# A change to a kernel

A Trainium2 kernel in Tile. Each change is traced through the code before it is run; then its result is given, and at the end why.

## The inputs

From the reference program:

~~~python
D_MODEL = 1024
BATCH = 1
SEQ = 512
DEPTH = 2
GRID_W = 64
CTX_LEN = 256
EXPAND = 2
D_INNER = EXPAND * D_MODEL
HG_HEAD_DIM = 128
HG_HEADS = D_INNER // HG_HEAD_DIM
HG_STREAMS = 5
FT_GROUPS = 8
FT_GROUP_DIM = D_INNER // FT_GROUPS
CHUNK = 64
N_MIXERS = 2
N_HGRN = (DEPTH + 1) // 2
N_FOURIER = DEPTH // 2
EPS = 1e-6
kernel_name = "hgrn2_fnet_interleaved_prefix_dit"
_drawn_inputs = setup_inputs
def setup_inputs(seed: int = 0) -> dict:
    key = jax.random.key(seed)
    ks = jax.random.split(key, 14)
    D, E = D_MODEL, D_INNER
    nrm = jax.random.normal
    return {
        'x': nrm(ks[0], (BATCH, SEQ, D), jnp.float32),
        'c': nrm(ks[1], (BATCH, D), jnp.float32),
        'ctx': nrm(ks[2], (BATCH, CTX_LEN, D), jnp.float32),
        'c_ctx': nrm(ks[3], (D,), jnp.float32),
        'ada_w': nrm(ks[4], (DEPTH, D, 3 * D), jnp.float32) * (0.5 * D ** -0.5),
        'ada_b': nrm(ks[5], (DEPTH, 3 * D), jnp.float32) * 0.01,
        'norm_g': 1.0 + 0.05 * nrm(ks[6], (DEPTH, D), jnp.float32),
        'hg_w_in': nrm(ks[7], (N_HGRN, D, HG_STREAMS * E), jnp.float32) * D ** -0.5,
        'hg_lb_logits': 0.5 * nrm(ks[8], (N_HGRN + 1, 2, E), jnp.float32),
        'hg_norm_g': 1.0 + 0.05 * nrm(ks[9], (N_HGRN, HG_HEAD_DIM), jnp.float32),
        'hg_w_out': nrm(ks[10], (N_HGRN, E, D), jnp.float32) * E ** -0.5,
        'ft_w_in': nrm(ks[11], (N_FOURIER, D, 2 * E), jnp.float32) * D ** -0.5,
        'ft_w_out': nrm(ks[12], (N_FOURIER, E, D), jnp.float32) * E ** -0.5,
        'final_g': 1.0 + 0.05 * nrm(ks[13], (D,), jnp.float32),
    }
def setup_inputs(seed=0):
    import zlib
    import numpy as np
    out = dict(_drawn_inputs(seed))
    spreads = {}
    factors = {'ctx': 8.0,
     'c_ctx': 8.0,
     'ada_b': 5.662,
     'norm_g': 3.503,
     'hg_lb_logits': 7.273,
     'hg_norm_g': 5.146}
    for name, (base, spread) in spreads.items():
        noise = np.random.default_rng([zlib.crc32(name.encode()), seed]).standard_normal(out[name].shape)
        drawn = base * np.exp(spread * noise) if base else spread * noise
        out[name] = __import__('jax').numpy.asarray(drawn.astype(out[name].dtype))
    for name, factor in factors.items():
        out[name] = (out[name] * factor).astype(out[name].dtype)
    return out
~~~

## The kernel

This version passes the check below. Parts that the changes do not touch are left out, as marked.

~~~python
from contextlib import ExitStack
import concourse.bass as bass
import concourse.tile as tile
from concourse import mybir
from concourse._compat import with_exitstack
F32 = mybir.dt.float32
F32R = mybir.dt.float32r
U8 = mybir.dt.uint8
AF = mybir.ActivationFunctionType
ALU = mybir.AluOpType
PSUM = bass.MemoryType.PSUM
P = 128
D = 1024
KT = D // P
T = 512
NT = T // P
TC = 256
NTC = TC // P
NH = 16
NG = 8
NF = 258
EPS = 1e-6
def view(t, off, dims):
    return bass.AP(t.tensor, t.offset + off, [t.ap[0]] + dims)
@with_exitstack
def hgrn_fourier_kernel(ctx: ExitStack, tc: tile.TileContext, a):
# ... lines 27 to 35 stand in the diff
    def psP(name):
        return psum("P", 4, name)
    def psG(name):
        return psum("G", 2, name)
    def psM(name):
        return psum("M", 2, name)
    def split(hi, lo, src):
        s.activation(hi, src, AF.Copy)
        v.tensor_tensor(out=lo, in0=src, in1=hi.bitcast(F32), op=ALU.subtract)
    class Weights:
        def __init__(self, specs):
            self.specs, self.raw, self.parts = specs, [], []
        def loaded(self, n):
# ... lines 49 to 54 stand in the diff
        def halves(self, n):
            while len(self.parts) <= min(n, len(self.specs) - 1):
# ... lines 57 to 64 stand in the diff
                src = self.raw[j]
                if fold is not None:
                    src = fold(self, j)
# ... lines 68 to 74 stand in the diff
        pe.matmul(out, lh, rh, start=first, stop=False)
        pe.matmul(out, lh, rl, start=False, stop=False)
        pe.matmul(out, ll, rh, start=False, stop=last)
    st_start = ExitStack()
    p0 = st_start.enter_context(tc.tile_pool(name="p0", bufs=1))
    ident = pc.tile([P, P], F32, name="ident")
    nc.sync.dma_start(out=ident, in_=a["ident"])
    vrow = p0.tile([P, P], F32, name="vrow")
    nc.sync.dma_start(out=vrow[:65, :], in_=a["vecs"])
    lrow = p0.tile([32, 2, P], F32, name="lrow")
    nc.sync.dma_start(out=lrow, in_=a["lbl"].rearrange("l r c -> r l c"))
    xs = p0.tile([P, NT + NTC, D], F32, name="xs")
    wa = {}
    def ada_load(d):
        wa[d] = []
# ... lines 90 to 96 stand in the diff
            wa[d].append(w)
# ... lines 98 to 109 stand in the diff
    def keep_warm(n, name):
        wp = psG(name)
        for j in range(n):
            pe.matmul(wp, ones_r, view(ones_r, 0, [[0, 4], [1, P]]), start=True, stop=True)
    keep_warm(4, "warm0")
    vp = psM("vp")
    pe.transpose(vp[:, :65], vrow[:65, :], ident[:65, :65])
    vcol = pc.tile([P, 65], F32, name="vcol")
    v.tensor_copy(vcol, vp[:, :65])
    bp1 = pc.tile([P, 32], F32, name="bp1")
    v.tensor_scalar(out=bp1, in0=vcol[:, 16:48], scalar1=1.0, scalar2=None, op0=ALU.add)
    ngc = vcol[:, 64:65]
    lmx = p0.tile([32, P], F32, name="lmx")
# ... lines 123 to 137 left out
    v.tensor_tensor(out=lmx, in0=le[:, 0, :], in1=le[:, 1, :], op=ALU.add)
    v.reciprocal(lmx, lmx)
    v.tensor_tensor(out=lmx, in0=le[:, 0, :], in1=lmx, op=ALU.mult)
    lbc = pc.tile([P, 32], F32, name="lbc")
    omlb = pc.tile([P, 32], F32, name="omlb")
    def lower_bounds():
        lp = psM("lp")
        pe.transpose(lp[:, :32], lmx, ident[:32, :32])
        v.tensor_copy(lbc, lp[:, :32])
        v.tensor_scalar(out=omlb, in0=lbc, scalar1=-1.0, scalar2=1.0, op0=ALU.mult, op1=ALU.add)
    def rstd_of(ss, n, width, pool, name):
        r = pool.tile([P, n], F32, tag=f"rs{width}", name=f"rstd_{name}", bufs=4)
# ... lines 150 to 171 stand in the diff
    mcol = {}
    def ada_mm(d):
        rp = psM(f"rp{d}")
        for k in range(KT):
            j = 32 * (k % 4)
            pe.matmul(rp[j:j + 32, :256], spad[:, k, :], wa[d][k // 4][:, k % 4, :], start=(k < 4), stop=(k >= 4))
        row = p0.tile([P, 256], F32, tag="row", name=f"row{d}", bufs=2)
        s.activation(row, rp[:, :256], AF.Copy)
        mcol[d] = row
    def ada_cols(d):
# ... lines 182 to 184 left out
        v.tensor_scalar(out=acol[:, d, :], in0=mp[:, 2:4], scalar1=bp1[:, 8 + d:9 + d],
                        scalar2=vcol[:, 48 + d:49 + d], op0=ALU.add, op1=ALU.mult)
        v.tensor_scalar(out=bcol[:, d, :], in0=mp[:, 0:2], scalar1=vcol[:, 16 + d:17 + d], scalar2=None, op0=ALU.add)
    turned = {}
    def turn(d, e):
        n0, n1 = ((0, NT), (NT, NT + NTC))[e]
        tp = turned[d, e] = psG(f"tp{d}_{e}")
        for n in range(n0, n1):
            pe.transpose(tp[:, (n - n0) * P:(n - n0 + 1) * P], xs[:, n, d * P:(d + 1) * P], ident)
    def modulate(d, e):
        n0, n1, th, tl = ((0, NT, *hlat), (NT, NT + NTC, *hctx))[e]
# ... lines 196 to 220 stand in the diff
        spec(("o0", 1, k), a["hg_wout"][k], [P, D])
    def fold_sum(w, j):
        w.loaded(j + 1)
        eo = ph.tile([P, KT, P], F32, tag="hc11", name=f"eo{j}")
        v.tensor_tensor(out=eo, in0=w.raw[j], in1=w.raw[j + 1], op=ALU.add)
        return eo
    def fold_diff(w, j):
        eo = ph.tile([P, KT, P], F32, tag="hc11", name=f"eo{j}")
        v.tensor_tensor(out=eo, in0=w.raw[j - 1], in1=w.raw[j], op=ALU.subtract)
# ... lines 230 to 234 left out
    for gr in range(NG):
        spec(("u", gr, 0), a["ft_w"][gr, 0], [P, KT, P], fold_sum)
        spec(("u", gr, 1), a["ft_w"][gr, 1], [P, KT, P], fold_diff)
        for j in range(max(EARLY, 2 * gr + 2), min(16, 2 * gr + 4)):
            spec(("z",) + zl[j], a["ft_w"][zl[j][0], 2 + zl[j][1]], [P, KT, P])
    def fold_gate(w, j):
        v.tensor_tensor(out=w.raw[j], in0=w.raw[j], in1=gates[1], op=ALU.mult)
        return w.raw[j]
    for k in range(16):
        spec(("o1", k), a["ft_wout"][k], [P, D], fold_gate)
    W = Weights(specs)
    FIRST = (1, 2, 0, 3)
    with tc.manual_schedule(engines={mybir.EngineType.PE, mybir.EngineType.Activation, mybir.EngineType.DVE}):
        first = {}
        def product(j, k):
# ... lines 250 to 256 stand in the diff
        W.loaded(1)
        ada_load(3)
        ada_load(4)
# ... lines 260 to 268 stand in the diff
        for n in range(NT):
            normalize(n)
        ada_mm(0)
        keep_warm(3, "warm2")
        todo = {2: [(0, 0), (1, 0)], 3: [(0, 1), (1, 1), (2, 0), (2, 1)]}
        for d in range(KT):
# ... lines 275 to 281 left out
            for j, k in todo.get(d, [(j, d - 2) for j in range(3)] if d > 3 else []):
                product(j, k)
            if d == KT - 1:
                for n in range(NT, NT + NTC):
                    square(n)
            ada_cols(d)
# ... lines 288 to 301 stand in the diff
            modulate(d, 1)
# ... lines 303 to 320 stand in the diff
    sp = st_hgrn.enter_context(tc.tile_pool(name="sp", bufs=1))
    def ada_rest():
        todo = [(j, k) for j in range(4) for k in range(KT)]
        raws = []
# ... lines 325 to 331 stand in the diff
        for j in (0, 1, 2, 3):
            acc = sp.tile([P, D], F32, tag="acc", name=f"acc{j}")
            if j in (0, 3):
# ... lines 335 to 341 stand in the diff
                    v.tensor_scalar(out=acc, in0=raw, scalar1=scol[:, 0, k:k + 1], scalar2=None, op0=ALU.mult)
# ... lines 343 to 354 stand in the diff
                    pe.matmul(q[:, d:d + 1], acc[:, d * P:(d + 1) * P], ones[:, 0:1], start=True, stop=True)
                if j == 1:
                    v.tensor_tensor(out=b1, in0=q[:, :KT], in1=vcol[:, 32:40], op=ALU.add)
# ... lines 358 to 366 stand in the diff
        vt = sp.tile([P, NT + NTC, 256], F32, tag="vt", name=f"vt{pr}", bufs=2)
        vt_of[pr] = vt
        hl = [W.get(at["v", pr, b]) for b in range(2)]
        for m in range(0, NT + NTC, 2):
            ps_ = psP(f"vps{pr}_{m}")
            for i in range(2):
                n = m + i
                (th, tl), n0 = (hlat, n) if n < NT else (hctx, n - NT)
                for k in range(KT):
                    wh, wl = hl[k // 4]
                    lh, ll = th[k][:, n0 * P:(n0 + 1) * P], tl[k][:, n0 * P:(n0 + 1) * P]
                    mm3(ps_[:, i * 256:(i + 1) * 256], lh, ll, wh[:, k % 4, :], wl[:, k % 4, :], k == 0, k == KT - 1)
                if i == 0:
                    yield None
            s.activation(vt[:, m:m + 2, :].rearrange("p a b -> p (a b)"), ps_, AF.Copy)
            yield None
    def lat_proj(ps_, wh, wl, th, tl):
        for k in range(KT):
            mm3(ps_, wh[:, k, :], wl[:, k, :], th[:, k, :], tl[:, k, :], k == 0, k == KT - 1)
# ... lines 386 to 458 stand in the diff
            sps = psM(f"s0_{i}")
            for e in range(2):
                for n in range(NTC):
                    pe.matmul(sps[:, e * P:(e + 1) * P], kct[:, e * 2 + n, :], vt[:, NT + n, vc:vc + P],
                              start=(n == 0), stop=(n == NTC - 1))
            s.activation(st[:, 0, 0, :], sps[:, :P], AF.Copy)
            s.activation(st[:, 1, NT - 1, :], sps[:, P:2 * P], AF.Copy)
        extra = {1: ctx_decay, 3: ctx_turn, 6: ctx_state}
        am = sp.tile([P, NT, P], F32, tag="am", name=f"am{i}")
        def side(h):
            kk = sp.tile([P, T], F32, tag="kk", name=f"kk{i}_{h}", bufs=2)
            s.activation(view(kk, 0, [[2 * h, T // (2 * h)], [h, 2], [1, h]]),
                         view(z4, 2 * T, [[2 * h, T // (2 * h)], [T + h, 2], [1, h]]), AF.Copy)
            return kk
        def sums(srcs):
            gp = psM(f"cs{i}")
            for e, src in enumerate(srcs):
                for j in range(4):
                    pe.matmul(gp[32 * j:32 * j + 32, e * P:(e + 1) * P], ones[:, :32],
# ... lines 478 to 494 stand in the diff
                dims = [[2 * h, 64 // h], [T + h, 2], [1, h]]
                for n in range(NT):
                    pe.matmul(gp[:, n * P:(n + 1) * P], kk[:, n * P:(n + 1) * P], view(z4, n * P, dims),
                              start=True, stop=True)
# ... lines 499 to 510 stand in the diff
                v.tensor_tensor(out=amc, in0=own, in1=own_m.unsqueeze(1).broadcast_to([P, NT, 32]), op=ALU.mult)
                v.copy_predicated(amc, near_m.unsqueeze(1).broadcast_to([P, NT, 32]), near)
# ... lines 513 to 518 stand in the diff
                    for j in range(0, P, h):
                        c = slice(j, j + h)
                        o = slice(j ^ h, (j ^ h) + h)
                        s.activation(am[c, :, o], g3[c, :, o], AF.Copy)
# ... lines 523 to 529 stand in the diff
            if lev in extra:
                extra[lev]()
            yield
        vt = vt_of[i // 2]
        kt = [sp.tile([P, 3, P], F32, tag="kk", name=f"kt{i}_{e}", bufs=2) for e in range(2)]
        for e in range(2):
            tp = psM(f"ktp{i}_{e}")
            for n in range(3):
                c0 = (n + e) * P
                pe.transpose(tp[:, n * P:(n + 1) * P], z4[:, 2 + e, c0:c0 + P], ident)
            s.activation(kt[e].rearrange("p a b -> p (a b)"), tp[:, :3 * P], AF.Copy)
        yield
        for e in range(2):
# ... lines 543 to 545 left out
            for n in (range(3) if e == 0 else range(2, -1, -1)):
                src, dst = (n, n + 1) if e == 0 else (n + 1, n)
# ... lines 548 to 551 left out
        for n in range(NT):
            o = op[:, n * P:(n + 1) * P]
            pe.matmul(o, am[:, n, :], vt[:, n, vc:vc + P], start=True, stop=False)
            pe.matmul(o, z4[:, 1, n * P:(n + 1) * P], st[:, 0, n, :], start=False, stop=False)
            pe.matmul(o, z4[:, 0, n * P:(n + 1) * P], st[:, 1, n, :], start=False, stop=True)
        os_ = sp.tile([P, NT, P], F32, tag="os", name=f"os{i}")
        oss = sp.tile([P, NT], F32, tag="oss", name=f"oss{i}", bufs=2)
        for n in range(NT):
            s.activation(os_[:, n, :], op[:, n * P:(n + 1) * P], AF.Square, accum_out=oss[:, n:n + 1])
        r = rstd_of(oss, NT, P, sp, f"o{i}")
        yield
        for n in range(NT):
            s.activation(os_[:, n, :], op[:, n * P:(n + 1) * P], AF.Copy, scale=r[:, n:n + 1])
        yield
# ... lines 566 to 585 stand in the diff
        mm3(acc_of(m, hf), y2[:, 0, cm], y2[:, 1, cm], w[0][:, c], w[1][:, c], first, last)
# ... lines 587 to 593 stand in the diff
            yield
    def out0_late():
        for k in range(LAST, 16):
            w = W.get(at["o0", 0, k])
            for r in range(2):
                y2 = y_parts(k, r)
                for m in (2 * r, 2 * r + 1):
                    for hf in range(2):
                        out0_step(k, y2, w, m, hf, r == 1 and k == LAST, r == 0 and k == 15)
            yield
        held = []
        for k in range(LAST):
            held.append((k, y_parts(k, 1), W.get(at["o0", 1, k])))
# ... lines 607 to 615 left out
        for pr in range(NH // 2):
# ... lines 617 to 629 left out
    for made in projections():
        advance()
        if made is not None:
            scans.append(made)
# ... lines 634 to 636 left out
    filler = out0_early()
    for k in range(LAST):
        advance()
        next(filler)
    while scans:
        advance()
# ... lines 643 to 649 stand in the diff
    h1h = ph.tile([P, KT, T], F32R, tag="hlh", name="h1h")
    h1l = ph.tile([P, KT, T], F32R, tag="hll", name="h1l")
    tabs, dg = [], [None] * NT
    def table(n):
        traw = pw.tile([P, 2, NF], F32, tag="wr", name=f"traw{n}")
        nc.sync.dma_start(out=traw, in_=a["tab"][:, n])
        tab = fp.tile([P, 2, 2, NF], F32R, tag=f"tb{n}", name=f"tab{n}")
        split(tab[:, :, 0, :], tab[:, :, 1, :], traw)
# ... lines 658 to 663 stand in the diff
            t = fp.tile([P, 512], F32, tag="jk", name=f"res{n}_{hf}", bufs=2)
            v.tensor_tensor(out=t, in0=acc[hf], in1=gates[0][:, c], op=ALU.mult)
            v.tensor_tensor(out=x1[:, n, c], in0=x1[:, n, c], in1=t, op=ALU.add)
    def sum_sq(dst, col, src, name):
        for hf in range(2):
            c = slice(hf * 512, hf * 512 + 512)
            jk = fp.tile([P, 512], F32, tag="jk", name=f"{name}{hf}", bufs=2)
            s.activation(jk, src[:, c], AF.Square, accum_out=dst[:, 2 * col + hf:2 * col + hf + 1])
        tot = fp.tile([P, 1], F32, tag="tot", name=f"{name}t", bufs=2)
        v.tensor_tensor(out=tot, in0=dst[:, 2 * col:2 * col + 1], in1=dst[:, 2 * col + 1:2 * col + 2], op=ALU.add)
        return rstd_of(tot, 1, D, fp, name)
    def tail0(n, acc):
        residual(n, acc)
# ... lines 677 to 682 left out
    def turn1(d, r):
        tp = (psP if r == 0 else psM)(f"h1t{d}_{r}")
# ... lines 685 to 688 left out
        h32 = fp.tile([P, 256], F32, tag="jk", name=f"h132_{d}_{r}", bufs=2)
# ... lines 690 to 697 left out
        draw = pw.tile([P, 4, P], F32, tag="wr", name="draw")
# ... lines 699 to 702 left out
    for k, _ in enumerate(out0_late()):
# ... lines 704 to 720 left out
    def z_full(key):
        wh, wl = W.get(at[("z",) + key])
# ... lines 723 to 731 left out
    early = [(zl[j], psP(f"ze{j}"), W.parts[at[("z",) + zl[j]]]) for j in range(EARLY)]
    for key, zp, wp in early:
        z_half(zp, wp, 0)
    for d in range(KT):
        turn1(d, 1)
    for key, zp, wp in early:
        z_half(zp, wp, 1)
        z_act(key, zp)
    hx = [[None] * KT for _ in range(2)]
    for d in range(KT):
        for e in range(2):
            hp = psG(f"hp{d}_{e}")
            c = slice(d * P, (d + 1) * P)
# ... lines 745 to 751 stand in the diff
                                   op0=ALU.mult, op1=ALU.subtract)
            if e == 0:
                h0 = fp.tile([P, 2], F32, tag="h0", name=f"h0_{d}", bufs=2)
                v.tensor_scalar(out=h0[:, 0:1], in0=b1[:, d:d + 1], scalar1=float(T / (T * 256.0) ** 0.5), scalar2=None, op0=ALU.mult)
                v.scalar_tensor_tensor(out=h0[:, 1:2], in0=hp[:, 0:1], scalar=a1[:, d:d + 1], in1=h0[:, 0:1],
                                       op0=ALU.mult, op1=ALU.add)
                v.tensor_copy(ht[:, 0, 0:1], h0[:, 1:2])
                v.tensor_tensor(out=ht[:, 1, 0:1], in0=h0[:, 1:2], in1=ht[:, 0, 0:1].bitcast(F32), op=ALU.subtract)
            hx[e][d] = ht
    wm = pw.tile([P, KT, NG], F32, tag="wr", name="wm")
    nc.sync.dma_start(out=wm, in_=a["ft_mid"])
    wmh = ph.tile([P, KT, P], F32R, tag="hc00", name="wmh")
# ... lines 764 to 778 left out
    for gr in range(NG):
        u2 = fp.tile([P, 2, 2, NF], F32R, tag=f"tb{2 + gr % 2}", name=f"u{gr}")
        for e in range(2):
            wh, wl = W.get(at["u", gr, e])
# ... lines 783 to 791 left out
        for sl in range(2):
            tp = psG(f"dp{gr}_{sl}")
            for e in range(2):
                mm3(tp[:, :NF], dft[:, 0, sl * 2 + e, :], dft[:, 1, sl * 2 + e, :], u2[:, e, 0, :], u2[:, e, 1, :],
                    e == 0, e == 1)
            tps.append(tp)
        y2 = fp.tile([P, 2, T], F32, tag=f"xn{gr // 2}_{gr % 2}", name=f"yf{gr}")
        for sl in range(2):
            zz = zs_of[gr, sl]
            v.tensor_tensor(out=y2[:, sl, :257], in0=tps[sl][:, :257], in1=zz[:, :257], op=ALU.mult)
# ... lines 802 to 808 stand in the diff
    held = []
    rs = {}
    def finish(m):
        for hf in range(2):
            c = slice(hf * 512, hf * 512 + 512)
            v.scalar_tensor_tensor(out=x1[:, m, c], in0=x1[:, m, c], scalar=rs[m], in1=fg[:, c],
                                   op0=ALU.mult, op1=ALU.mult)
            nc.sync.dma_start(out=a["out"][m * P:(m + 1) * P, c], in_=x1[:, m, c])
    for k in range(16):
        wh, wl = W.get(at["o1", k])
        y2 = fp.tile([P, 2, T], F32R, tag=f"tb{k % 4}", name=f"o1y{k}")
        split(y2[:, 0], y2[:, 1], yg[k // 2][:, k % 2, :])
# ... lines 821 to 837 left out
        held = []
def _layouts(x, c, ctx, c_ctx, ada_w, ada_b, norm_g, hg_w_in, hg_lb_logits, hg_norm_g, hg_w_out, ft_w_in,
# ... lines 840 to 843 left out
    x, c, ctx, c_ctx, ada_w, ada_b, norm_g, hg_w_in, hg_lb_logits, hg_norm_g, hg_w_out, ft_w_in, ft_w_out, final_g = [
# ... lines 845 to 871 left out
    for lev in range(7):
# ... lines 873 to 876 left out
    kk = np.arange(257)
# ... lines 878 to 884 left out
    for sl, lo in ((0, ia), (1, ib)):
# ... lines 886 to 891 left out
def kernel(**inputs):
# ... lines 893 to 900 left out
    got = run_bass_kernel_spmd(nc, [arrays], core_ids=[0])
    return got.results[0]["out"].reshape(1, T, D)
~~~

## The check

Each version is built for the chip and then run in the instruction-level simulator with its race detector on. The run must end, and the outputs must be finite and agree with the reference within bounds. A version can fail by a data race, a semaphore race, a deadlock, NaN or inf, wrong values, a read of memory that it has not written, or a refusal by the build. The simulator fills memory that was never written with NaN and refuses most reads of bytes that still belong to an earlier tile. Tile gives a tile its slot at its first write; tiles of one tag take their slots in the order in which the code first writes them, while other ready work may be reordered; a deadlock over slots is found when the kernel is built.

## Change 1, to the kernel above

~~~diff
--- before.py
+++ after.py
@@ -27,9 +27,11 @@
     nc = tc.nc
     v, s, g, pe = nc.vector, nc.scalar, nc.gpsimd, nc.tensor
     pc = ctx.enter_context(tc.tile_pool(name="pc", bufs=1))
-    ph = ctx.enter_context(tc.tile_pool(name="ph", bufs=1))
     pw = ctx.enter_context(tc.tile_pool(name="pw", bufs=3))
     py = ctx.enter_context(tc.tile_pool(name="py", bufs=1))
+    pd = ctx.enter_context(tc.tile_pool(name="pd", bufs=1, space=bass.MemoryType.DRAM))
+    st_h = ExitStack()
+    ph = st_h.enter_context(tc.tile_pool(name="ph", bufs=1))
     pp = ctx.enter_context(tc.tile_pool(name="pp", bufs=1, space=PSUM))
     def psum(tag, bufs, name):
         return pp.tile([P, 512], F32, tag=tag, name=name, bufs=bufs)
@@ -49,6 +51,9 @@
             while len(self.raw) <= min(n, len(self.specs) - 1):
                 src, shape, _ = self.specs[len(self.raw)]
                 j = len(self.raw)
+                if src is None:
+                    self.raw.append(None)
+                    continue
                 raw = pw.tile(shape, F32, tag="wr", name=f"wr{j}")
                 nc.sync.dma_start(out=raw, in_=src)
                 self.raw.append(raw)
@@ -57,8 +62,11 @@
                 j = len(self.parts)
                 self.loaded(j)
                 shape, fold = self.specs[j][1:]
-                if j == 3:
-                    hi, lo = (py.tile(shape, F32R, tag=f"yp{6 + b}", name=f"wz{b}") for b in range(2))
+                if j in pieces:
+                    both = pw.tile([P, 2, KT // 2, P], F32R, tag="wh" if pieces[j] % 2 else "wl", name=f"wp{j}")
+                    hi, lo = both[:, 0], both[:, 1]
+                elif j == 3:
+                    hi, lo = (p0.tile(shape, F32R, tag=f"junk{b}", name=f"wz{b}") for b in range(2))
                 else:
                     hi = pw.tile(shape, F32R, tag="wh", name=f"wh{j}")
                     lo = pw.tile(shape, F32R, tag="wl", name=f"wl{j}")
@@ -68,7 +76,7 @@
                 split(hi, lo, src)
                 self.parts.append((hi, lo))
         def get(self, n):
-            self.halves(n + 1)
+            self.halves(n + 3 if n in pieces and pieces[n] < 4 else n + 1)
             self.loaded(n + 3)
             return self.parts[n]
     def mm3(out, lh, ll, rh, rl, first, last):
@@ -90,7 +98,7 @@
         for j in range(2):
             h = KT // 2
             if d < 4:
-                w = py.tile([P, h, 256], F32, tag=f"yp{2 * d + j}", name=f"wa{d}_{j}")
+                w = ph.tile([P, h, 256], F32, tag=f"t{2 * d + j}", name=f"wa{d}_{j}")
             else:
                 w = p0.tile([P, h, 256], F32, name=f"wa{d}_{j}")
             nc.sync.dma_start(out=w, in_=a["ada_a"][d][:, j * h:(j + 1) * h, :])
@@ -98,12 +106,12 @@
     for n in range(NT):
         nc.sync.dma_start(out=xs[:, n, :], in_=a["x"][n * P:(n + 1) * P, :])
     ada_load(0)
-    masks = pc.tile([P, 7, P], U8, name="masks")
+    masks = pc.tile([P, 4, P], U8, name="masks")
     near_m = pc.tile([P, 32], U8, name="near_m")
     own_m = pc.tile([P, 32], F32, name="own_m")
     ones = pc.tile([P, 256], F32, name="ones")
     v.memset(ones, 1.0)
-    ones_r = pc.tile([P, P], F32R, name="ones_r")
+    ones_r = p0.tile([P, P], F32R, name="ones_r")
     v.tensor_copy(ones_r, ones[:, :P])
     nhalf = pc.tile([P, 8], F32, name="nhalf")
     g.memset(nhalf, -0.5)
@@ -150,22 +158,26 @@
         g.tensor_scalar(out=r, in0=ss, scalar1=1.0 / width, scalar2=EPS, op0=ALU.mult, op1=ALU.add)
         g.tensor_tensor(out=r, in0=r, in1=nhalf[:, :n], op=ALU.pow)
         return r
-    hlh = ph.tile([P, KT, T], F32R, tag="hlh", name="hlh")
-    hll = ph.tile([P, KT, T], F32R, tag="hll", name="hll")
-    hc4 = [[ph.tile([P, KT // 2, TC], F32R, tag=f"hc{b}{j}", name=f"hc{b}{j}") for j in range(2)] for b in range(2)]
-    hlat = ([hlh[:, k, :] for k in range(KT)], [hll[:, k, :] for k in range(KT)])
-    hctx = tuple([hc4[b][k // 4][:, k % 4, :] for k in range(KT)] for b in range(2))
+    N = T + TC
+    hlh = ph.tile([P, KT, N], F32R, name="hlh")
+    hll = ph.tile([P, KT, N], F32R, name="hll")
+    tiled = [t.rearrange("p k (n e c) -> p k e n c", e=2, c=P) for t in (hlh, hll)]
+    mix = [None] * 4
+    hlat = ([hlh[:, k, :T] for k in range(KT)], [hll[:, k, :T] for k in range(KT)])
+    hctx = ([hlh[:, k, T:] for k in range(KT)], [hll[:, k, T:] for k in range(KT)])
     acol = pc.tile([P, KT, 2], F32, name="acol")
     bcol = pc.tile([P, KT, 2], F32, name="bcol")
     ss = p0.tile([P, NT + NTC], F32, name="ss")
-    junk = p0.tile([P, D], F32, tag="junk", name="junk")
-    junk2 = p0.tile([P, D], F32, name="junk2")
+    junk = [None, None]
     def square(n):
+        if n < 2 or n == NT:
+            for b in range(2):
+                junk[b] = p0.tile([P, D], F32, tag=f"junk{b}", name=f"junk{n}_{b}")
         if n % 2:
-            v.scalar_tensor_tensor(out=junk2, in0=xs[:, n, :], scalar=1.0, in1=xs[:, n, :], op0=ALU.mult, op1=ALU.mult,
+            v.scalar_tensor_tensor(out=junk[1], in0=xs[:, n, :], scalar=1.0, in1=xs[:, n, :], op0=ALU.mult, op1=ALU.mult,
                                    accum_out=ss[:, n:n + 1])
         else:
-            s.activation(junk, xs[:, n, :], AF.Square, accum_out=ss[:, n:n + 1])
+            s.activation(junk[0], xs[:, n, :], AF.Square, accum_out=ss[:, n:n + 1])
     def normalize(n):
         rst = rstd_of(ss[:, n:n + 1], 1, D, p0, f"x{n}")
         v.tensor_scalar(out=xs[:, n, :], in0=xs[:, n, :], scalar1=rst, scalar2=None, op0=ALU.mult)
@@ -196,25 +208,67 @@
         w = (n1 - n0) * P
         tp = turned[d, e]
         s.activation(th[d], tp[:, :w], AF.Identity, scale=acol[:, d, e:e + 1], bias=bcol[:, d, e:e + 1])
-        h32 = p0.tile([P, T], F32, tag="h32", name=f"h32_{d}_{e}", bufs=2)
+        h32 = xs[:, n0:n1, d * P:(d + 1) * P]
+        t3 = tp[:, :w].rearrange("p (n c) -> p n c", c=P)
         if e == 0 and d % 2:
-            s.activation(h32[:, :w], tp[:, :w], AF.Identity, scale=acol[:, d, e:e + 1], bias=bcol[:, d, e:e + 1])
+            s.activation(h32, t3, AF.Identity, scale=acol[:, d, e:e + 1], bias=bcol[:, d, e:e + 1])
         else:
-            v.tensor_scalar(out=h32[:, :w], in0=tp[:, :w], scalar1=acol[:, d, e:e + 1], scalar2=bcol[:, d, e:e + 1],
+            v.tensor_scalar(out=h32, in0=t3, scalar1=acol[:, d, e:e + 1], scalar2=bcol[:, d, e:e + 1],
                             op0=ALU.mult, op1=ALU.add)
-        v.tensor_tensor(out=tl[d], in0=h32[:, :w], in1=th[d].bitcast(F32), op=ALU.subtract)
+        v.tensor_tensor(out=tl[d].rearrange("p (n c) -> p n c", c=P), in0=h32,
+                        in1=th[d].bitcast(F32).rearrange("p (n c) -> p n c", c=P), op=ALU.subtract)
+    def mixes(k0, k1, e):
+        m, n0 = ((2, 0), (1, NT))[e]
+        xt = xs.rearrange("p n (h k c) -> p h k n c", h=2, c=P)
+        def part(kh, half, k):
+            return xt[:, kh, k, n0 + half:n0 + half + 2 * m - 1:2, :]
+        for t in range(4):
+            if mix[t] is None:
+                mix[t] = [ph.tile([P, KT // 2, N // 2], F32R, tag=f"t{2 * t + b}", name=f"mix{t}_{b}") for b in range(2)]
+        for k in range(k0, k1):
+            b11, b12, b21, b22 = (part(kh, half, k) for kh in range(2) for half in range(2))
+            g.tensor_tensor(out=b22, in0=b22, in1=b12, op=ALU.subtract)
+            g.tensor_tensor(out=b12, in0=b12, in1=b11, op=ALU.subtract)
+            g.tensor_tensor(out=b11, in0=b22, in1=b11, op=ALU.add)
+            g.tensor_tensor(out=b21, in0=b21, in1=b11, op=ALU.subtract)
+            for t, src in ((2, b22), (0, b12), (1, b11), (3, b21)):
+                c = slice(0, 2 * P) if e == 0 else slice(2 * P, 3 * P)
+                hi, lo = (mix[t][b][:, k, c].rearrange("p (n c) -> p n c", c=P) for b in range(2))
+                split(hi, lo, src)
     specs = []
     at = {}
+    pieces = {}
     def spec(key, src, shape, fold=None):
         at[key] = len(specs)
         specs.append((src, shape, fold))
+    def fold_piece(w, j):
+        p = pieces[j]
+        w.loaded(j - p + 1)
+        f1, f2 = w.raw[j - p], w.raw[j - p + 1]
+        a11, a12, a21, a22 = f1[:, :4], f1[:, 4:], f2[:, :4], f2[:, 4:]
+        if p == 2:
+            v.tensor_tensor(out=a21, in0=a21, in1=a22, op=ALU.add)
+            v.tensor_tensor(out=a11, in0=a21, in1=a11, op=ALU.subtract)
+        elif p == 4:
+            v.tensor_tensor(out=a21, in0=a22, in1=a11, op=ALU.subtract)
+        elif p == 5:
+            v.tensor_tensor(out=a12, in0=a12, in1=a11, op=ALU.subtract)
+        return (a11, a12, a11, a21, a21, a12, a22)[p]
+    def head_specs(i):
+        if i == 0:
+            for st in (1, 2):
+                spec(("w", i, st), a["hg_w"][i, st], [P, KT, P])
+        else:
+            for p in range(7):
+                pieces[len(specs)] = p
+                spec(("f", i, p), a["hg_w"][i, 1 + p] if p < 2 else None, [P, KT, P], fold_piece)
+        for st in (0, 3):
+            spec(("w", i, st), a["hg_w"][i, st], [P, KT, P])
     for pr in range(NH // 2):
-        for st in (1, 2, 0, 3):
-            spec(("w", 2 * pr, st), a["hg_w"][2 * pr, st], [P, KT, P])
+        head_specs(2 * pr)
         for b in range(2):
             spec(("v", pr, b), a["hg_v"][pr, b], [P, 4, 256])
-        for st in (1, 2, 0, 3):
-            spec(("w", 2 * pr + 1, st), a["hg_w"][2 * pr + 1, st], [P, KT, P])
+        head_specs(2 * pr + 1)
     for k in range(16):
         spec(("o0", 0, k), a["hg_wout"][k], [P, D])
     for k in range(13):
@@ -250,7 +304,7 @@
             st = FIRST[j]
             if k == 0:
                 first[st] = psP(f"first{st}")
-            mm3(first[st], W.parts[j][0][:, k, :], W.parts[j][1][:, k, :], hlh[:, k, :], hll[:, k, :], k == 0, k == KT - 1)
+            mm3(first[st], W.parts[j][0][:, k, :], W.parts[j][1][:, k, :], hlat[0][k], hlat[1][k], k == 0, k == KT - 1)
         W.loaded(0)
         ada_load(1)
         ada_load(2)
@@ -260,9 +314,11 @@
         W.loaded(2)
         for d in range(5, KT):
             ada_load(d)
-        W.loaded(3)
         for n in range(NTC):
             nc.sync.dma_start(out=xs[:, NT + n, :], in_=a["ctx"][n * P:(n + 1) * P, :])
+        W.loaded(3)
+        mraw = p0.tile([P, 5, P], F32, name="mraw")
+        nc.sync.dma_start(out=mraw, in_=a["masks"][:, :5, :])
         keep_warm(24, "warm1")
         for n in range(NT):
             square(n)
@@ -288,14 +344,23 @@
             modulate(d, 0)
             if d < 3:
                 W.halves(d)
-            if d == 6:
-                W.halves(3)
+            if d >= KT // 2:
+                mixes(d - 4, d - 3, 0)
+        W.halves(3)
         for j in range(3):
             product(j, KT - 2)
         for n in range(NT, NT + NTC):
             normalize(n)
         for j in range(3):
             product(j, KT - 1)
+        g.tensor_copy(masks, mraw[:, 1:])
+        for t, src in ((own_m, ident), (near_m, mraw[:, 0, :])):
+            msum = p0.tile([P, 32], F32, tag="msum", name=f"msum{t.name}", bufs=2) if t is near_m else own_m
+            g.tensor_tensor(out=msum, in0=src[:, 0:32], in1=src[:, 32:64], op=ALU.add)
+            for j in (64, 96):
+                g.tensor_tensor(out=msum, in0=msum, in1=src[:, j:j + 32], op=ALU.add)
+            if t is near_m:
+                g.tensor_copy(near_m, msum)
         for d in range(2):
             turn(d, 1)
         for d in range(KT):
@@ -303,18 +368,12 @@
             product(3, d)
             if d + 2 < KT:
                 turn(d + 2, 1)
-    mraw = p0.tile([P, 7, P], F32, tag="junk", name="mraw")
-    nc.sync.dma_start(out=mraw, in_=a["masks"])
-    g.tensor_copy(masks, mraw)
-    for t, src in ((own_m, ident), (near_m, mraw[:, 0, :])):
-        msum = p0.tile([P, 32], F32, tag="msum", name=f"msum{t.name}", bufs=2) if t is near_m else own_m
-        g.tensor_tensor(out=msum, in0=src[:, 0:32], in1=src[:, 32:64], op=ALU.add)
-        for j in (64, 96):
-            g.tensor_tensor(out=msum, in0=msum, in1=src[:, j:j + 32], op=ALU.add)
-        if t is near_m:
-            g.tensor_copy(near_m, msum)
+            if d in (5, 7):
+                mixes(d - 5, d - 3, 1)
     st_start.close()
-    gates = [pc.tile([P, D], F32, tag=f"gate{j}", name=f"gate{j}") for j in range(2)]
+    grow = [pd.tile([1, D], F32, name=f"grow{j}") for j in range(2)]
+    gates = [None, None]
+    yd = [pd.tile([P, T], F32, name=f"yd{i}") for i in range(13)]
     a1 = pc.tile([P, KT], F32, name="a1")
     b1 = pc.tile([P, KT], F32, name="b1")
     st_hgrn = ExitStack()
@@ -325,7 +384,7 @@
         def fetch():
             if len(raws) < len(todo):
                 j, k = todo[len(raws)]
-                raw = sp.tile([P, D], F32, tag="ar", name=f"ar{j}_{k}", bufs=2)
+                raw = sp.tile([P, D], F32, tag="ar", name=f"ar{j}_{k}")
                 nc.sync.dma_start(out=raw, in_=a["ada_r"][j, k])
                 raws.append(raw)
         fetch()
@@ -335,7 +394,6 @@
                 v.memset(acc, 0.0)
                 nc.sync.dma_start(out=acc[0:1, :], in_=a["brow"][(0 if j == 0 else 1):(1 if j == 0 else 2), :])
             for k in range(KT):
-                fetch()
                 yield
                 raw = raws[j * KT + k]
                 if k == 0 and j in (1, 2):
@@ -343,12 +401,14 @@
                 else:
                     v.scalar_tensor_tensor(out=acc, in0=raw, scalar=scol[:, 0, k:k + 1], in1=acc,
                                            op0=ALU.mult, op1=ALU.add)
+                fetch()
             yield
             if j in (0, 3):
                 for h in range(2):
                     q = psM(f"gtp{j}_{h}")
                     pe.matmul(q, ones[:, :P], acc[:, h * 512:(h + 1) * 512], start=True, stop=True)
-                    s.activation(gates[0 if j == 0 else 1][:, h * 512:(h + 1) * 512], q, AF.Copy)
+                    s.activation(acc[0:1, h * 512:(h + 1) * 512], q[0:1, :], AF.Copy)
+                nc.sync.dma_start(out=grow[0 if j == 0 else 1], in_=acc[0:1, :])
             else:
                 q = psM(f"gtp{j}")
                 for d in range(KT):
@@ -358,9 +418,9 @@
                 else:
                     v.tensor_tensor(out=a1, in0=q[:, :KT], in1=bp1[:, 24:32], op=ALU.add)
                     v.tensor_tensor(out=a1, in0=a1, in1=vcol[:, 56:64], op=ALU.mult)
+    LAST = 13
     vt_of = {}
     ys = []
-    ypair = [None]
     rr = sp.tile([P, 2, TC], F32, name="rr")
     v.memset(rr, 1.0)
     def proj_v(pr):
@@ -386,73 +446,102 @@
             if k == KT // 2 - 1:
                 yield None
     def proj(i):
-        fl = sp.tile([P, 2, T], F32, tag="fl", name=f"fl{i}", bufs=2)
+        ff = sp.tile([P, 2, N], F32, tag="ff", name=f"ff{i}", bufs=2)
         z4 = sp.tile([P, 4, T], F32, tag="z4", name=f"z4_{i}", bufs=2)
-        fc = sp.tile([P, 2, TC], F32, tag="fc", name=f"fc{i}", bufs=2)
-        def gate(src, dst, col):
-            s.activation(dst, src, AF.Sigmoid)
-            s.activation(dst, dst, AF.Identity, scale=omlb[:, col:col + 1], bias=lbc[:, col:col + 1])
-        def ctx_gate(st, wh, wl):
-            pcx = (psG if i == 0 else psP)(f"pfc{i}_{st}")
-            for k in range(KT):
-                mm3(pcx[:, :TC], wh[:, k, :], wl[:, k, :], hctx[0][k], hctx[1][k], k == 0, k == KT - 1)
-            gate(pcx[:, :TC], fc[:, st - 1, :], (st - 1) * NH + i)
-        def lat_gate(st, pl):
-            gate(pl, fl[:, 2 - st, :], (st - 1) * NH + i)
-            s.activation(z4[:, 1 + st, :], fl[:, 2 - st, :], AF.Identity, scale=-1.0, bias=1.0)
+        def gate(st):
+            col = (st - 1) * NH + i
+            s.activation(ff[:, 2 - st, :], ff[:, 2 - st, :], AF.Identity, scale=omlb[:, col:col + 1], bias=lbc[:, col:col + 1])
+            s.activation(z4[:, 1 + st, :], ff[:, 2 - st, :T], AF.Identity, scale=-1.0, bias=1.0)
         q = sp.tile([P, T], F32, tag="q", name=f"q{i}", bufs=2)
         zs = sp.tile([P, T], F32, tag="zs", name=f"zs{i}", bufs=2)
         def silu(pl, dst):
             s.activation(dst, pl, AF.Sigmoid)
             v.tensor_tensor(out=dst, in0=pl, in1=dst, op=ALU.mult)
             if dst is q:
-                v.tensor_tensor(out=z4[:, 0:2, :], in0=fl, in1=q.unsqueeze(1).broadcast_to([P, 2, T]), op=ALU.mult)
+                v.tensor_tensor(out=z4[:, 0:2, :], in0=ff[:, :, :T], in1=q.unsqueeze(1).broadcast_to([P, 2, T]), op=ALU.mult)
         if i == 0:
             for st in (1, 2):
-                lat_gate(st, first[st])
-            silu(first[0], q)
+                s.activation(ff[:, 2 - st, :T], first[st], AF.Sigmoid)
             for st in (1, 2):
                 wh, wl = W.get(at["w", i, st])
-                ctx_gate(st, wh, wl)
+                pcx = psG(f"pfc{st}")
+                for k in range(KT):
+                    mm3(pcx[:, :TC], wh[:, k, :], wl[:, k, :], hctx[0][k], hctx[1][k], k == 0, k == KT - 1)
+                s.activation(ff[:, 2 - st, T:], pcx[:, :TC], AF.Sigmoid)
+                gate(st)
+            silu(first[0], q)
             silu(first[3], zs)
             W.get(at["w", i, 3])
-            yield scan(i, fl, z4, fc, q, zs)
+            yield scan(i, ff, z4, q, zs)
             return
-        for st in (1, 2):
-            wh, wl = W.get(at["w", i, st])
-            pl = psP(f"pf{i}_{st}")
-            yield from lat_proj(pl, wh, wl, hlh, hll)
-            lat_gate(st, pl)
-            yield None
-            ctx_gate(st, wh, wl)
-            yield None
+        base = at["f", i, 0]
+        nh = N // 2
+        def out(st, half):
+            return ff[:, 2 - st].rearrange("p (n e c) -> p e n c", e=2, c=P)[:, half]
+        def tri(t):
+            return t[:, :nh].rearrange("p (n c) -> p n c", c=P)
+        def prod(p, rhs):
+            acc = psP(f"px{i}_{p}")
+            hi, lo = W.get(base + p)
+            for k in range(KT // 2):
+                mm3(tri(acc), hi[:, k, :], lo[:, k, :], rhs(0, k), rhs(1, k), k == 0, k == KT // 2 - 1)
+            return acc
+        def block(kh, half):
+            return lambda b, k: tiled[b][:, kh * 4 + k, half]
+        def mixed(t):
+            return lambda b, k: mix[t][b][:, k, :].rearrange("p (n c) -> p n c", c=P)
+        def kept(acc, name):
+            c = sp.tile([P, nh], F32, tag="cc", name=f"{name}{i}", bufs=2)
+            s.activation(c, acc[:, :nh], AF.Copy)
+            return c
+        def add(eng, dst, x, y):
+            eng.tensor_tensor(out=dst, in0=x, in1=y, op=ALU.add)
+        u = kept(prod(0, block(0, 0)), "u")
+        yield None
+        add(v, out(1, 0), tri(prod(1, block(1, 0))), tri(u))
+        yield None
+        add(v, u, prod(2, mixed(1))[:, :nh], u)
+        yield None
+        c5 = kept(prod(3, mixed(0)), "c5")
+        add(g, out(1, 1), tri(u), tri(c5))
+        yield None
+        add(v, u, prod(4, mixed(2))[:, :nh], u)
+        add(g, out(2, 1), tri(u), tri(c5))
+        yield None
+        add(v, out(1, 1), tri(prod(5, block(1, 1))), out(1, 1))
+        s.activation(ff[:, 1, :], ff[:, 1, :], AF.Sigmoid)
+        gate(1)
+        yield None
+        add(v, out(2, 0), tri(prod(6, mixed(3))), tri(u))
+        s.activation(ff[:, 0, :], ff[:, 0, :], AF.Sigmoid)
+        gate(2)
+        yield None
         for st, dst in ((0, q), (3, zs)):
             wh, wl = W.get(at["w", i, st])
             pl = psP(f"pq{i}_{st}")
-            yield from lat_proj(pl, wh, wl, hlh, hll)
+            yield from lat_proj(pl, wh, wl, hlh[:, :, :T], hll[:, :, :T])
             silu(pl, dst)
             if st == 0:
                 yield None
             else:
-                yield scan(i, fl, z4, fc, q, zs)
-    def scan(i, fl, z4, fc, q, zs):
+                yield scan(i, ff, z4, q, zs)
+    def scan(i, ff, z4, q, zs):
         vc = (i % 2) * P
         st = sp.tile([P, 2, NT, P], F32, tag="st", name=f"st{i}")
-        kc = fc
         kct = sp.tile([P, 4, P], F32, tag="os", name=f"kct{i}")
         def ctx_decay():
-            v.tensor_tensor_scan(out=rr[:, 0, TC - 2::-1], data0=fc[:, 0, TC - 1:0:-1], data1=ones[:, :TC - 1],
+            v.tensor_tensor_scan(out=rr[:, 1, TC - 2::-1], data0=ff[:, 1, N - 1:T:-1], data1=ones[:, :TC - 1],
                                  initial=1.0, op0=ALU.mult, op1=ALU.mult)
-            v.tensor_tensor_scan(out=rr[:, 1, 1:TC], data0=fc[:, 1, 0:TC - 1], data1=ones[:, :TC - 1],
+            v.tensor_tensor_scan(out=rr[:, 0, 1:TC], data0=ff[:, 0, T:N - 1], data1=ones[:, :TC - 1],
                                  initial=1.0, op0=ALU.mult, op1=ALU.mult)
-            s.activation(kc, fc, AF.Identity, scale=-1.0, bias=1.0)
-            v.tensor_tensor(out=kc, in0=kc, in1=rr, op=ALU.mult)
+            s.activation(ff[:, :, T:], ff[:, :, T:], AF.Identity, scale=-1.0, bias=1.0)
+            v.tensor_tensor(out=ff[:, :, T:], in0=ff[:, :, T:], in1=rr, op=ALU.mult)
         def ctx_turn():
             tp = psM(f"ctp{i}")
             for e in range(2):
                 for n in range(NTC):
                     b = e * 2 + n
-                    pe.transpose(tp[:, b * P:(b + 1) * P], kc[:, e, n * P:(n + 1) * P], ident)
+                    pe.transpose(tp[:, b * P:(b + 1) * P], ff[:, 1 - e, T + n * P:T + (n + 1) * P], ident)
             s.activation(kct.rearrange("p a b -> p (a b)"), tp, AF.Copy)
         def ctx_state():
             vt = vt_of[i // 2]
@@ -478,17 +567,18 @@
                               view(src, 32 * j, [[P, NT], [1, 32]]), start=True, stop=True)
             return [view(gp, e * P, [[32, NT], [1, 32]]) for e in range(2)]
         def level_mask(lev):
-            return masks[:, lev, :].unsqueeze(1).broadcast_to([P, NT, P])
-        ks = sp.tile([P, T], F32, tag="pr", name=f"ks{i}")
+            return masks[:, lev - 1, :].unsqueeze(1).broadcast_to([P, NT, P])
+        ks = sp.tile([P, T], F32, tag="kk", name=f"ks{i}", bufs=2)
         v.tensor_tensor(out=ks, in0=z4[:, 2, :], in1=z4[:, 3, :], op=ALU.add)
         v.tensor_tensor(out=ks, in0=ks, in1=q, op=ALU.mult)
-        pn = sp.tile([P, T], F32, tag="pn", name=f"pn{i}")
+        pn = sp.tile([P, T], F32, tag="kk", name=f"pn{i}", bufs=2)
         v.tensor_tensor(out=pn.rearrange("p (m e) -> p m e", e=2), in0=view(z4, 0, [[2, T // 2], [T + 1, 2]]),
                         in1=view(z4, 3 * T + 1, [[2, T // 2], [-T - 1, 2]]), op=ALU.mult)
-        tt = fl
+        tt = ff
         h = 1
         for lev in range(7):
             nb = T // h
+            gs = N if lev == 0 else nb
             gp = None
             if lev > 0:
                 gp = psG(f"gp{i}_{lev}")
@@ -499,12 +589,10 @@
             for e in range(2):
                 za = view(z4, e * (T + h), [[2 * T, 2], [2 * h, T // (2 * h)], [1, h]])
                 if e == 0:
-                    ta = view(tt, 1, [[nb, 2], [2, nb // 2], [0, h]])
+                    ta = view(tt, 1, [[gs, 2], [2, nb // 2], [0, h]])
                 else:
-                    ta = view(tt, nb, [[-nb, 2], [2, nb // 2], [0, h]])
+                    ta = view(tt, gs, [[-gs, 2], [2, nb // 2], [0, h]])
                 v.tensor_tensor(out=za, in0=za, in1=ta, op=ALU.mult)
-            if lev < 6:
-                kk = side(2 * h)
             if lev == 0:
                 own, near = sums((ks, pn))
                 amc = sp.tile([P, NT, 32], F32, tag="amc", name=f"amc{i}")
@@ -513,6 +601,8 @@
                 for j in range(4):
                     c = slice(32 * j, 32 * j + 32)
                     s.activation(am[c, :, c], amc[c], AF.Copy)
+            if lev < 6:
+                kk = side(2 * h)
             if lev > 0:
                 g3 = gp.rearrange("p (n t) -> p n t", n=NT)
                 if lev >= 5:
@@ -523,7 +613,7 @@
                 else:
                     v.copy_predicated(am, level_mask(lev), g3)
             tn = sp.tile([P, 2, nb // 2], F32, tag=f"tt{lev}", name=f"tt{i}_{lev}")
-            v.tensor_tensor(out=tn, in0=view(tt, 0, [[nb, 2], [2, nb // 2]]), in1=view(tt, 1, [[nb, 2], [2, nb // 2]]),
+            v.tensor_tensor(out=tn, in0=view(tt, 0, [[gs, 2], [2, nb // 2]]), in1=view(tt, 1, [[gs, 2], [2, nb // 2]]),
                             op=ALU.mult)
             tt = tn
             h *= 2
@@ -566,20 +656,30 @@
         tp = psM(f"otp{i}")
         for n in range(NT):
             pe.transpose(tp[:, n * P:(n + 1) * P], os_[:, n, :], ident)
-        if i % 2 == 0:
-            ypair[0] = py.tile([P, 2, T], F32, tag=f"yp{i // 2}", name=f"y{i}")
-        y = ypair[0][:, i % 2, :]
+        y = py.tile([P, T], F32, tag="y" if i < LAST else f"y{i}", name=f"y{i}")
         v.scalar_tensor_tensor(out=y, in0=tp, scalar=ngc, in1=zs, op0=ALU.mult, op1=ALU.mult)
+        if i < LAST:
+            nc.sync.dma_start(out=yd[i], in_=y)
         ys.append(y)
-    LAST = 13
     acc0 = {}
     def acc_of(m, hf):
         if (m, hf) not in acc0:
             acc0[m, hf] = (psP, psP, psG, psM)[m](f"o0a{m}_{hf}")
         return acc0[m, hf]
-    def y_parts(k, r):
-        y2 = pw.tile([P, 2, 256], F32R, tag="yh", name=f"o0y{r}_{k}", bufs=2)
-        split(y2[:, 0], y2[:, 1], ys[k][:, r * 256:(r + 1) * 256])
+    back = [(k, 0) for k in range(LAST)], [(k, 1) for k in range(LAST)]
+    got = {}
+    def y_fetch(k, r, ahead):
+        n = back[r].index((k, r))
+        for kk, _ in back[r][:n + 1 + ahead]:
+            if (kk, r) not in got:
+                t = got[kk, r] = (fp if r else sp).tile([P, 256], F32, tag="yr" if r else "cc", name=f"yr{r}_{kk}",
+                                                        bufs=3 if r else 2)
+                nc.sync.dma_start(out=t, in_=yd[kk][:, r * 256:(r + 1) * 256])
+        return got[k, r]
+    def y_parts(k, r, late=True):
+        y2 = (fp if late else sp).tile([P, 2, 256], F32R, tag="o0y" if late else "q", name=f"o0y{r}_{k}", bufs=2)
+        src = ys[k][:, r * 256:(r + 1) * 256] if k >= LAST else y_fetch(k, r, 2 if late else 1)
+        split(y2[:, 0], y2[:, 1], src)
         return y2
     def out0_step(k, y2, w, m, hf, first, last):
         c, cm = slice(hf * 512, hf * 512 + 512), slice((m % 2) * P, (m % 2) * P + P)
@@ -587,7 +687,7 @@
     def out0_early():
         for k in range(LAST):
             w = W.get(at["o0", 0, k])
-            y2 = y_parts(k, 0)
+            y2 = y_parts(k, 0, False)
             for m in range(2):
                 for hf in range(2):
                     out0_step(k, y2, w, m, hf, k == 0, False)
@@ -643,7 +743,9 @@
     for _ in side_work:
         pass
     st_hgrn.close()
+    st_h.close()
     fp = ctx.enter_context(tc.tile_pool(name="fp", bufs=1))
+    ph = ctx.enter_context(tc.tile_pool(name="ph1", bufs=1))
     x1 = fp.tile([P, NT, D], F32, name="x1")
     ss1 = fp.tile([P, 2 * NT], F32, name="ss1")
     xn = [[fp.tile([P, D], F32R, tag=f"xn{n}_{b}", name=f"xn{n}_{b}") for b in range(2)] for n in range(NT)]
@@ -658,6 +760,9 @@
         tabs.append(tab)
     for n in range(NT):
         nc.sync.dma_start(out=x1[:, n, :], in_=a["x"][n * P:(n + 1) * P, :])
+    for j in range(2):
+        gates[j] = fp.tile([P, D], F32, tag=f"gate{j}", name=f"gate{j}")
+        nc.sync.dma_start(out=gates[j], in_=grow[j].broadcast_to([P, D]))
     def residual(n, acc):
         for hf in range(2):
             c = slice(hf * 512, hf * 512 + 512)
@@ -745,7 +850,7 @@
             for n in range(NT):
                 mm3(hp[:, :NF], xn[n][0][:, c], xn[n][1][:, c], tabs[n][:, e, 0, :], tabs[n][:, e, 1, :], n == 0, n == NT - 1)
             if e == 0:
-                htp = py.tile([P, 2, 2, NF], F32R, tag=f"yp{d}", name=f"ht{d}")
+                htp = ph.tile([P, 2, 2, NF], F32R, tag=f"ht{d}", name=f"ht{d}")
             ht = htp[:, e]
             s.activation(ht[:, 0, :], hp[:, :NF], AF.Copy, scale=a1[:, d:d + 1])
             v.scalar_tensor_tensor(out=ht[:, 1, :], in0=hp[:, :NF], scalar=a1[:, d:d + 1], in1=ht[:, 0, :].bitcast(F32),
@@ -802,7 +907,7 @@
             v.tensor_tensor(out=y2[:, sl, 257:], in0=tps[1 - sl][:, 255:0:-1], in1=zz[:, 257:], op=ALU.mult)
             v.tensor_tensor(out=y2[0:1, sl, 257:], in0=tps[sl][0:1, 255:0:-1], in1=zz[0:1, 257:], op=ALU.mult)
         yg.append(y2)
-    fg = pc.tile([P, D], F32, tag="gate0", name="fg")
+    fg = fp.tile([P, D], F32, tag="gate0", name="fg")
     nc.sync.dma_start(out=fg, in_=a["fg"].broadcast_to([P, D]))
     ss2 = fp.tile([P, 2 * NT], F32, name="ss2")
     banks = [[(psP, psP, psM, psG)[m](f"o1a{m}_{hf}") for hf in range(2)] for m in range(NT)]
~~~

### Trace

1. Inventory, in diff order.
   - Pools: `ph` moves into `st_h`, and a DRAM pool `pd` appears.
   - Weights: specs with `src is None`; half-size pieces `both` on tags wh/wl; spec 3 on `junk0/1`; `get` looks further ahead.
   - `wa` goes to tags t0..t7 of `ph`; `masks` shrinks to 4 levels; `ones_r` goes to `p0`.
   - `hlh/hll` become [P,8,768]; `junk` pairs; `h32` is written into `xs`; `mixes`, `fold_piece` and `head_specs` are new.
   - The load of `mraw` moves. `gates` become DRAM rows `grow`, and y tiles 0..12 go to `yd`.
   - `ada_rest`: tag ar drops to one buffer and `fetch` moves.
   - `proj` makes seven products into `ff`; `scan` reads `ff`; ks/pn go to tag kk; `side` moves.
   - `y_fetch`, `y_parts`, the reopened `ph1`, gates in `fp`, and ht tags come last.

2. Is the seven-product algebra right? `mixes` makes, in order, b22=B22-B12 (T3), b12=B12-B11 (T1), b11=T3+B11 (T2) and b21=B21-T2. They go to mix 2, 0, 1, 3. The weights give p0=A11, p1=A12, p2=A21+A22-A11, p3=A21+A22, p4=A22-p2=A11-A21, p5=A12-p2, p6=A22. Then out(1,0)=P0+P1; u=P0+P2; out(1,1)=u+P3+P5; u+=P4; out(2,1)=u+P3; out(2,0)=u+P6. Expanding the last: A11B11+p2·T2+(A11-A21)T3+A22(B21-T2) reduces to A21B11+A22B21. All four blocks agree.

3. Are in-place folds ordered after the splits that need the old bytes? p2 overwrites a11 after p0's split, p4 overwrites a21 after p3's, and p5 overwrites a12 after p1's. `halves` emits them in index order, so Tile holds each write behind the earlier reads.

4. Are block columns consistent? `tiled` uses `(n e c)` with n=3, so half 0 is tiles 0, 2, 4 and half 1 is tiles 1, 3, 5. `mix` puts latent pairs at columns 0:256 and ctx at 256:384. `part` for e=0 slices half:half+3:2 (2 tiles), for e=1 one tile. Output [P,3,128] is 384 fp32, inside one PSUM bank.

5. Does `mixes` read `xs` before `modulate` writes it? At d=4 it takes k=0, needing column blocks 0 and 4; at d=7 k=3, needing 3 and 7. For ctx, d=5 takes k=0,1 (blocks 4, 5) and d=7 takes k=2,3 (6, 7). Each is written by then. `h32` overwrites only block d, already transposed into `tp`; `turn` ahead reads other blocks.

6. Weight slots: tags wr, wh, wl have 3 slots each. At prod(0), after `halves(n + 3)`, wl holds base-1, p0, p2; wh holds base-1, p1, p3. p4 takes base-1's slot, p6 takes p0's. Every displaced tile's reads are emitted earlier. For wr: f1 and f2 stay; get(base+4) loads w0 as third; get(base+5) loads w3 into f1's slot, whose last read is p5's split, emitted at get(base+3). get(base+6) uses f2's slot after p6's split. No cycle.

7. Start phase. `junk` tiles for n=4,5 are written at d=7, while `W.halves(3)` comes after the loop, so wz waits for squares already emitted. junk0_1 is created and never written, so it takes no slot. `wz` is read only by product(3, d), before `st_start.close()`; head 0's later `W.get(at["w", i, 3])` discards its result. The moved `W.loaded(3)` waits for raw 0, freed by `W.halves(d)` at d=0; the ctx loads now stand ahead of it. Mix tiles follow `wa[0..3]`; the calls to `ada_mm` are left out, though the earlier code reused wa[3]'s slots at d=6.

8. Scan indexing. Level 0 has row stride gs=768: e=0 pairs z4 rows 0, 2 with ff rows 0, 1 odd; e=1 pairs rows 1, 3 with ff rows 1, 0 even, as before. ctx: `ff[:, 1, N - 1:T:-1]` is 767..513, 255 elements into rr[:,1]; `ff[:, 0, T:N - 1]` is 255 into rr[:,0,1:]. The memset supplies the missing 1.0. `1 - e` in `ctx_turn` restores the old direction order. Masks: mraw levels 1..4 become masks 0..3; `lev - 1` for lev 1..4 matches, since 5 and 6 copy blocks and 0 uses own/near.

9. kk has two slots. ks and pn are read in `sums`, and `side` now follows, so it takes ks's slot after that read. kt pairs follow the last level's read.

10. Operand rules. The GpSimd adds take u, c5 and ff, all SBUF. VectorE adds take one PSUM input. The two-input PSUM hazard in the Trainium skill's PSUM page does not arise, nor GpSimd on PSUM. The weight pieces and the mix tiles are written as F32R by `split`.

11. DRAM round trips. `grow` is written from acc[0:1] after both matmuls on each half read it; `side_work` is drained before the gates load. Could `y_fetch` read `yd[k+1]` unwritten? Filler k=0 needs yd[0], yd[1], long done; k=11 needs yd[12]. Per pair, projection now yields about 28 times against roughly a dozen per scan, and eleven more advances precede k=11. `advance` is left out, but head 12 has two heads behind it. DMA completion is not ordered by queue (Trainium skill, DMA page); Tile tracks the pool tile and supplies the wait. For yr, look-ahead 2 with 3 slots displaces a tile already split; cc has look-ahead 1 with 2 slots.

12. `ar` with one slot: raw is used, then `fetch()` refills, so raws stays one ahead and the last call is guarded.

13. Space, scan phase, in bytes: pc about 3168; pw 36864; py 4·2048=8192; ph 49152+8·6144=98304. sp: ff 12288, z4 16384, q+zs 8192, cc 3072, st 4096, os 2048, rr 2048, vt 12288, acc+ar 8192, kk 4096, am+amc 2560, tt 4064, small 192, together 79520. The total is about 226048 against 229376 active. That exceeds 208 KiB (212992), which would be a refusal if that limit applied. The passing version adds to pc about 12256, pw 40960, py 33024, ph 49152, sp 84640: about 220032, also above 212992, so that limit is not the one enforced. The late-phase total cannot be formed: the z and dft tiles are left out.

14. Pool order: p0 and sp close before `st_h`, and `fp` and `ph1` open afterwards. The folds see the new `ph` through the closure, and u folds come only late.

15. Weighing. No printed line gives a wrong value or an unordered access. The riskiest access is the in-place weight folding across seven pieces, closed by the index order of `halves` and the return tuple of `fold_piece`. The remaining doubt is space, with little spare in the scan phase and an unseen late phase. The forecast is a pass.

Verdict before the run: it passes the check (chance of passing: 77 in 100).

### Result

The version passed the check. It also gave the right result on a Trainium2 chip.

## Why change 1 passed

A near version deadlocked:

~~~text
DeadlockException: Deadlock detected!
Tile wr6_820 (needed by I-821, InstDMACopy from kernel.py::58) is waiting for a slot of tag 'wr' of pool 'pw' (bufs=3); all of that tag's slots are held by wr3_174, wr4_779, wr5_818.
Tile wh4_814 (needed by I-816, InstActivation from kernel.py::45) is waiting for a slot of tag 'wh' of pool 'pw' (bufs=3); all of that tag's slots are held by wh0_260, wh1_288, wh2_324.
Tile junk4_0_537 (needed by I-539, InstActivation from kernel.py::180) is waiting for a slot of tag 't0' of pool 'ph' (bufs=1); all of that tag's slots are held by mix0_0_398.
[cut]
~~~

From that version to this one (the hunks that bear on the fault; 2 others are left out):

~~~diff
--- before.py
+++ after.py
@@ -173,5 +173,5 @@
         if n < 2 or n == NT:
             for b in range(2):
-                junk[b] = (p0 if n < NT else ph).tile([P, D], F32, tag=f"junk{b}" if n < NT else f"t{b}", name=f"junk{n}_{b}")
+                junk[b] = p0.tile([P, D], F32, tag=f"junk{b}", name=f"junk{n}_{b}")
         if n % 2:
             v.scalar_tensor_tensor(out=junk[1], in0=xs[:, n, :], scalar=1.0, in1=xs[:, n, :], op0=ALU.mult, op1=ALU.mult,
@@ -318,5 +318,5 @@
             nc.sync.dma_start(out=xs[:, NT + n, :], in_=a["ctx"][n * P:(n + 1) * P, :])
         W.loaded(3)
-        mraw = ph.tile([P, 5, P], F32, tag="t0", name="mraw")
+        mraw = p0.tile([P, 5, P], F32, name="mraw")
         nc.sync.dma_start(out=mraw, in_=a["masks"][:, :5, :])
         keep_warm(24, "warm1")
~~~

The place most easily broken is where the sums of squares of the context rows put their scratch. In the near version `junk4_0` took tag `t0` of `ph`, a tag with one slot. `mixes` at `d` = 4 had already written `mix0_0` there, and that tile lives on: head 1 still reads it through `mixed(0)`, and later heads read it too.

`square(4)` runs at `d == KT - 1`, on an engine inside `tc.manual_schedule`, so its Activation write I-539 cannot step aside. It waits for a slot that only much later products free, and those depend on later Activation work. The message names this pair outright: `junk4_0` needs `t0`, held by `mix0_0`. The waits of `wh4` and `wr6` are likely backlog behind it.

The line that prevents this is `junk[b] = p0.tile([P, D], F32, tag=f"junk{b}", name=f"junk{n}_{b}")`. The earlier holders of those `p0` tags are scratch whose last writes are already emitted, and `wz` takes the tags only afterwards, at `W.halves(3)`.

`mraw` also left `t0` for its own `p0` tile. The message shows `mix0_0`, not `mraw`, as the holder, so that move is not shown to be needed. The rule that a slot is taken at first write comes from the check's text; that the next tile waits while the slot is held, from the message.

The trace in hindsight. Step 7 came nearest: it ordered `junk` and `wz`, but never asked whether that scratch could meet the long-lived mix tiles, and it said nothing of `mraw`'s slot. Step 15 named weight folding as the riskiest access instead.

Step 11, "two heads behind it": with `NH = 16`, heads 13, 14 and 15 follow head 12, so three. Step 11, "eleven more advances precede k=11": `advance()` stands before `next(filler)`, so twelve do. Step 6, "emitted at get(base+3)": `get` calls `self.halves(n + 3)` for a piece below 4, so the split of p5 is already emitted at get(base+2); the ordering it was used for still holds.

The result settles step 13's doubt about space in both phases. Steps 7, 11 and 13 rested partly on left-out lines: the `ada_mm` calls, `advance`, and the late tiles.

To carry over. When scratch is moved onto a one-slot tag shared with other tiles, list the tag's first writes in code order and check that each earlier holder's last access comes before the next first write on the manually scheduled engines.
